# A change to a kernel

A Trainium2 kernel in raw Bass. Each change is traced through the code before it is run; then its result is given, and at the end why.

## The inputs

From the reference program:

~~~python
D_MODEL = 1024
BATCH = 1
SEQ = 512
DEPTH = 1
PLE_DIM = 256
MIX_WIDTH = D_MODEL
ATTN_WIDTH = MIX_WIDTH // 2
CONV_WIDTH = MIX_WIDTH - ATTN_WIDTH
V_DIM = 64
NOPE_DIM = 64
ROPE_DIM = 32
N_ATTN_HEADS = ATTN_WIDTH // V_DIM
Q_RANK = D_MODEL // 4
KV_RANK = D_MODEL // 4
N_CONV_GROUPS = 8
CONV_K = 3
IN_COLS = Q_RANK + KV_RANK + ROPE_DIM + 3 * CONV_WIDTH
D_FF = ((8 * D_MODEL // 3 + 255) // 256) * 256
ROPE_THETA = 10000.0
Q_BLOCK = 128
EPS = 1e-6
DEPTH_2 = 2
CHUNK = 64
N_MIXERS = 2
RET_HEADS = 4
RET_DK = D_MODEL // RET_HEADS
RET_DV = 2 * RET_DK
RET_QK = RET_HEADS * RET_DK
RET_VW = RET_HEADS * RET_DV
ROPE_BASE = 10000.0
ATT_HEADS = 16
ATT_DH = D_MODEL // ATT_HEADS
PAST_CHUNKS = 8
BAND_PAST = PAST_CHUNKS * CHUNK
BAND = (PAST_CHUNKS + 1) * CHUNK
MAX_REL = 256
REL_TABLE = MAX_REL + CHUNK
D_FF_2 = 4 * D_MODEL
_drawn_inputs = setup_inputs
def setup_inputs(seed=0):
    out = dict(first_inputs(seed))
    for name, value in second_inputs(seed + 1).items():
        if name != "x":
            out[name + "_2"] = value
    return out
def setup_inputs(seed=0):
    import zlib
    import numpy as np
    out = dict(_drawn_inputs(seed))
    spreads = {}
    factors = {'ple_norm': 3.065,
     'mix_norm_g_2': 4.024,
     'ret_gn_g_2': 8.0,
     'att_rel_bias_2': 8.0,
     'mlp_norm_g_2': 3.259}
    for name, (base, spread) in spreads.items():
        noise = np.random.default_rng([zlib.crc32(name.encode()), seed]).standard_normal(out[name].shape)
        drawn = base * np.exp(spread * noise) if base else spread * noise
        out[name] = __import__('jax').numpy.asarray(drawn.astype(out[name].dtype))
    for name, factor in factors.items():
        out[name] = (out[name] * factor).astype(out[name].dtype)
    return out
~~~

## The kernel

This version passes the check below. Parts that the changes do not touch are left out, as marked.

~~~python
from contextlib import ExitStack
import concourse.bass as bass
from concourse import mybir
F32 = mybir.dt.float32
F32R = mybir.dt.float32r
I32 = mybir.dt.int32
ALU = mybir.AluOpType
ACT = mybir.ActivationFunctionType
P = 128
S = 512
D = 1024
KD = D // P
CH = 2048
EPS = 1e-6
MASKED = -3.0e38
FMIN = -3.4028235e38
# ... lines 17 to 22 left out
ROPE = 32
CONV = 512
H1 = 8
NOPE = 64
DQ = NOPE + ROPE
# ... lines 28 to 33 left out
H2 = 16
# ... lines 35 to 49 left out
    def __init__(self, prev, groups, iters=1):
        self.chunks, self.groups, self.iters = len(groups), sum(groups), iters
        self.upto = [sum(groups[:j]) for j in range(len(groups) + 1)]
        self.pair = ((self.groups + 1) // 2, self.groups // 2)
        self.prev = prev
        if prev is None:
            self.chunk0, self.group0, self.pair0 = 0, 0, (0, 0)
        else:
            self.chunk0 = prev.chunk0 + prev.chunks * prev.iters
            self.group0 = prev.group0 + prev.groups * prev.iters
            self.pair0 = tuple(prev.pair0[p] + prev.pair[p] * prev.iters for p in (0, 1))
        assert iters == 1 or self.chunks % 2 == 0
    def chunk(self, j, i=0):
        return Chunk(self, j, i)
    def group(self, pos, i=0):
        return Group(self, pos, i)
class Chunk:
    def __init__(self, ph, j, i):
        self.slot = (ph.chunk0 + j) % 2
        self.number = ph.chunk0 + j + i * ph.chunks
        self.loads = ((ph.chunk0 + j) // 2 + 1) * 16 + i * (ph.chunks // 2 * 16)
        self.early = isinstance(self.number, int) and self.number < 2
        if j >= 2:
            self.two_before = ph.group0 + i * ph.groups + ph.upto[j - 1]
        elif j == 1 and not self.early:
            self.two_before = ph.group0 + i * ph.groups
        elif not self.early:
            p = ph.prev
            self.two_before = ph.group0 - (p.upto[-1] - p.upto[-2])
class Group:
    def __init__(self, ph, pos, i):
        self.pair = pos % 2
        self.done = ph.group0 + pos + 1 + i * ph.groups
        self.empty = (ph.pair0[self.pair] + pos // 2) * 2 + i * (2 * ph.pair[self.pair])
        self.virgin = isinstance(self.empty, int) and self.empty == 0
    def bank(self, m):
        return 2 * self.pair + m
    def freed(self, m):
        return self.empty + m + 1
MIX = Phase(None, [1] * 8)
UKV = Phase(MIX, [4])
UQ = Phase(UKV, [4])
# ... lines 92 to 95 left out
GATE = Phase(FFN_LAST, [1] * 4)
RET = Phase(GATE, [1, 1, 1, 1, 1, 1, 2, 2], RH)
# ... lines 98 to 103 stand in the diff
    def __init__(self, prev, n, split):
        self.n, self.split = n, split
        self.index = prev.index + 1 if prev else 0
        self.sq0 = prev.sq0 + prev.n if prev else 0
        self.acc0 = prev.acc0 + prev.n - 1 if prev else 0
        self.out0 = prev.out0 + prev.split if prev else 0
# ... lines 110 to 119 left out
N_MLPA = Norm(N_RET, 8, 8)
N_ATT = Norm(N_MLPA, 8, 8)
N_MLPB = Norm(N_ATT, 8, 8)
N_FINAL = Norm(N_MLPB, 8, 0)
SEMAPHORES = """x_in0 x_in1 p_in rows0_in rows_in pos_in ident_in freq_in kr_in mask_in ext_in ext_out bias_in0
# ... lines 125 to 128 left out
 conv_u conv conv_out kv_hi q_rope qr_hi qr_lo q_nope_hi q_rope_in q_rope_lo_in
 att_s att_mx att_nmx att_exp att_rs att_p att_t att_hi att_lo att_pv att_ohi att_o ext_built mask_set
# ... lines 131 to 136 stand in the diff
    with ExitStack() as ctx:
        def sb(name, shape, dt=F32):
# ... lines 139 to 141 left out
        pair_free = [s["pair_free0"], s["pair_free1"]]
        x = sb("x", [P, KD, S])
        o_at = nc.sbuf_base
        o_buf = sb("o_buf", [P, 8, S])
        probs_t = nc.alloc_sbuf_tensor_at("probs_t", (P, 8, S), F32R, offset=o_at)
        hn_hi = sb("hn_hi", [P, KD, S], F32R)
        hn_lo = sb("hn_lo", [P, KD, S], F32R)
        hid_at = nc.sbuf_base
        hid_hi = sb("hid_hi", [P, 16, S], F32R)
        hid_lo = sb("hid_lo", [P, 16, S], F32R)
# ... lines 152 to 154 left out
        w_hi = sb("w_hi", [P, 2, CH], F32R)
        w_lo = sb("w_lo", [P, 2, CH], F32R)
        scr = sb("scr", [P, 6, S])
        tab = sb("tab", [P, 2, S])
        aux = sb("aux", [P, 4, S])
# ... lines 160 to 166 stand in the diff
        rstd = sb("rstd", [P, S])
        ps = ctx.enter_context(nc.psum_tensor("ps", [P, 8, S], F32))
        ssq, sq, tmp, r_bc = scr[:, 0, :], scr[:, 1:3, :], scr[:, 3:5, :], scr[:, 5, :]
        sflat = scr[:, :, :].rearrange("p a b -> p (a b)")
        mx, nmx, sm, rs, r_col = (small[:, n, :] for n in range(5))
# ... lines 172 to 203 left out
        S_OFF = [0, 128, 384, 768]
        Q_ORDER = ((3, 1), (2, 3), (0, 3), (1, 4))
        K_ORDER = ((0, 1), (1, 3), (3, 3), (2, 4))
        Q1_HI = [hn_hi[0:DQ, h, :] for h in range(H1)]
        Q1_LO = [hn_lo[0:DQ, h, :] for h in range(H1)]
# ... lines 209 to 258 stand in the diff
        def ret_v(ap, j, d):
# ... lines 260 to 262 left out
        def _(sp):
            def load(c, src, k):
                if not c.early:
                    sp.wait_ge(s["w_lo_ready"], c.number - 1)
                cols = src.shape[-1]
                dst = raw[:, c.slot, 0:k * cols].rearrange("p (k c) -> p k c", k=k)
                sp.dma_start(dst, src).then_inc(raw_ready[c.slot], 16)
# ... lines 270 to 345 left out
            a_in = T["att_w_in_2"][0].rearrange("(k p) (t g c) -> t g p k c", p=P, t=3, c=256)
# ... lines 347 to 353 stand in the diff
                        .then_inc(s[f"bias_in{n % 4}"], 16)
            for j, (kind, g) in enumerate(ATT_ORDER):
                load(ATT.chunk(j), a_out[g] if kind == "o" else a_in["qkv".index(kind), g], 2 if kind == "o" else KD)
                if j == 1:
                    sp.wait_ge(s["ext_out"], 16)
# ... lines 359 to 368 stand in the diff
                cols = slice(half * D // 2, half * D // 2 + D // 2)
                sp.dma_start(out[0, :, cols].rearrange("(t p) c -> p t c", p=P), xt[:, :, cols])\
                    .then_inc(s["out_done"], 16)
            sp.wait_ge(s["out_done"], 32)
        @block.gpsimd
        def _(pool):
# ... lines 375 to 386 left out
            def lo(number, slot):
# ... lines 388 to 410 left out
        def _(pe):
            def chunk_ready(c):
                pe.wait_ge(s["w_lo_ready"], c.number + 1)
            def three(o, hi, lo, rhs_hi, rhs_lo, start, stop):
                pe.matmul(o, hi, rhs_hi, start=start, stop=False, skip_group_check=True)
                pe.matmul(o, hi, rhs_lo, start=False, stop=False, skip_group_check=True)
                return pe.matmul(o, lo, rhs_hi, start=False, stop=stop, skip_group_check=True)
            def group_empty(g):
                if not g.virgin:
                    pe.wait_ge(pair_free[g.pair], g.empty)
# ... lines 421 to 435 left out
            def normed(norm):
                return lambda k: pe.wait_ge(s["norm_lo"], norm.out0 + k + 1)
# ... lines 438 to 494 left out
            hi = w_hi[:, c.slot, :].rearrange("p (k t c) -> p k t c", k=2, t=2)
            lo = w_lo[:, c.slot, :].rearrange("p (k t c) -> p k t c", k=2, t=2)
            pe.wait_ge(s["norm_lo"], N_KV.out0 + 2)
            for n in range(2):
                g = UKV.group(n)
                group_empty(g)
                for m in range(2):
                    heads = slice((2 * n + m) * P, (2 * n + m) * P + P)
# ... lines 503 to 517 left out
            hi = w_hi[:, c.slot, :].rearrange("p (k c) -> p k c", k=2)
            lo = w_lo[:, c.slot, :].rearrange("p (k c) -> p k c", k=2)
            pe.wait_ge(s["norm_lo"], N_Q.out0 + 2)
            for n, tiles in enumerate(((4, 6), (5, 7), (0, 1), (2, 3))):
                g = UQ.group(n)
                group_empty(g)
                for m, tile in enumerate(tiles):
                    at = slice(tile * P, tile * P + P)
                    for k in range(2):
                        ins = three(ps[:, g.bank(m), :], hi[:, k, at], lo[:, k, at],
                                    hid_hi[:, k, :], hid_lo[:, k, :], k == 0, k == 1)
                ins.then_inc(s["group_done"], 1)
# ... lines 530 to 574 stand in the diff
                        scores(a, h + 2)
                    values(a, h)
                    if h + 1 < a.heads:
                        transposes(a, h + 1)
            for n in (2, 3):
                pe.wait_ge(pair_free[n % 2], UKV.group(n).freed(1))
# ... lines 581 to 583 left out
            for n in (2, 3):
                pe.wait_ge(pair_free[n % 2], UQ.group(n).freed(1))
# ... lines 586 to 599 left out
            pt = aux[:, 2:4, :].rearrange("p a (b c) -> p (a b) c", b=2)
# ... lines 601 to 700 left out
            def mlp(ph, norm, base):
                def body(i, first=False):
# ... lines 703 to 708 left out
                    for m in range(4):
                        chunk_ready(ph.chunk(4 + m, i))
                        product(ph.chunk(4 + m, i), ph.group(4 + m, i), 8, 256, 0, hid_hi, hid_lo,
                                (lambda k: pe.wait_ge(s["mlp_lo"], base + i * 8 + k + 1)) if m == 0 else None)
                body(0, first=True)
# ... lines 714 to 760 stand in the diff
                pe.wait_ge(s["fin_tmp"], f + 1)
# ... lines 762 to 765 left out
        def _(act):
            def split(c):
                act.wait_ge(raw_ready[c.slot], c.loads)
                if not c.early:
                    act.wait_ge(s["group_done"], c.two_before)
                act.activation(w_hi[:, c.slot, :], raw[:, c.slot, :], ACT.Copy).then_inc(s["w_hi_ready"], 1)
            def group_ready(g):
                act.wait_ge(s["group_done"], g.done)
# ... lines 774 to 889 left out
            for r in range(2):
                act.wait_ge(s["q_rope"], r + 1)
                act.activation(hid_hi[:, 2 + r, :], tmp[:, r, :], ACT.Copy).then_inc(s["qr_hi"], 1)
            for h in range(H1):
                g = UQ.group(2 + h // 4)
                group_ready(g)
                act.activation(hn_hi[0:NOPE, h, :], ps[64 * (h % 2):64 * (h % 2) + 64, g.bank(h % 4 // 2), :],
                               ACT.Copy).then_inc(s["q_nope_hi"], 1)
# ... lines 898 to 920 stand in the diff
                prob_hi(a, 0)
                for h in range(a.heads):
                    empty_out(a, h)
                    if h + 1 < a.heads:
                        prob_hi(a, h + 1)
                    if h + 2 < a.heads:
                        exps(a, h + 2)
# ... lines 928 to 930 left out
            act.wait_ge(s["att_o"], H1)
# ... lines 932 to 1040 left out
            def tokens_hi(g, slot, sem):
                group_ready(g)
                for t in range(4):
                    half = slice((t % 2) * 256, (t % 2) * 256 + 256)
                    act.activation(hid_hi[:, slot + t // 2, half], ps[:, g.bank(t // 2), half], ACT.Copy,
                                   scale=r_col[:, t:t + 1]).then_inc(sem, 1)
# ... lines 1047 to 1104 left out
            def mlp(ph, norm, base, next_norm, next_gain):
# ... lines 1106 to 1131 left out
                for m in range(4):
# ... lines 1133 to 1137 left out
                    for t in range(2):
                        act.wait_ge(pair_free[g.pair], g.freed(t))
# ... lines 1140 to 1143 left out
                        split(following)
            gained_x(N_MLPA, [RET.group(n, RH - 1) for n in range(6, 10)], "mlp_norm_g_2", 0, MLP_A.chunk(1))
# ... lines 1146 to 1158 stand in the diff
            act.wait_ge(s["col_r"], 2)
            split(ATT.chunk(2))
            take(0)
# ... lines 1162 to 1177 stand in the diff
            for f in range(KD):
                act.wait_ge(s["fin_t"], f + 1)
# ... lines 1180 to 1183 left out
        def _(dve):
            def sums(norm, t, squares=sq):
# ... lines 1186 to 1188 left out
                dve.tensor_tensor(ssq, ssq, squares[:, t % 2, :], ALU.add).then_inc(s["norm_acc"], 1)
# ... lines 1190 to 1214 left out
            def tokens_lo(g, slot, sem, before):
                for t in range(4):
                    half = slice((t % 2) * 256, (t % 2) * 256 + 256)
                    dve.wait_ge(sem, before + t // 2 * 2 + 2)
                    ins = dve.scalar_tensor_tensor(hid_lo[:, slot + t // 2, half], ps[:, g.bank(t // 2), half],
                                                   r_col[:, t:t + 1], hid_hi[:, slot + t // 2, half].bitcast(F32),
                                                   ALU.mult, ALU.subtract)
                    if t % 2:
                        ins.then_inc(pair_free[g.pair], 1)
            def scaled(g, m, dst, r=r_bc):
                dve.tensor_tensor(dst, ps[:, g.bank(m), :], r, ALU.mult).then_inc(pair_free[g.pair], 1)
            def group_ready(g):
                dve.wait_ge(s["group_done"], g.done)
# ... lines 1228 to 1359 left out
            for r in range(2):
# ... lines 1361 to 1369 left out
                dve.tensor_tensor(tmp[:, r, :], tmp[:, r, :], sq[:, r, :], ALU.add).then_inc(s["q_rope"], 1)
                dve.wait_ge(s["q_rope"], r + 1)
                dve.wait_ge(s["qr_hi"], r + 1)
                dve.tensor_tensor(hid_lo[:, 2 + r, :], tmp[:, r, :], hid_hi[:, 2 + r, :].bitcast(F32),
                                  ALU.subtract).then_inc(s["qr_lo"], 1)
            for h in range(H1):
                g = UQ.group(2 + h // 4)
                dve.wait_ge(s["q_nope_hi"], h + 1)
                ins = dve.tensor_tensor(hn_lo[0:NOPE, h, :],
                                        ps[64 * (h % 2):64 * (h % 2) + 64, g.bank(h % 4 // 2), :],
                                        hn_hi[0:NOPE, h, :].bitcast(F32), ALU.subtract)
# ... lines 1381 to 1430 stand in the diff
                        probabilities(a, h + 2)
            dve.wait_ge(s["mask_in"], 16)
            attend(ATT1)
            dve.wait_ge(s["att_pv"], H1)
# ... lines 1435 to 1459 left out
            def ffn(ph, i, g_hid, kt, next_norm=None):
                for j in range(kt // 2):
                    gate, up = ph.group(2 * j, i), ph.group(2 * j + 1, i)
                    done = g_hid + 2 * j
# ... lines 1464 to 1663 left out
            for h in range(4):
                dve.memset(aux[0:64, h, 448:512], MASKED).then_inc(s["mask_set"], 1)
            mlp(MLP_A, N_MLPA, 0, N_ATT, ("mix_norm_g_2", 8))
            dve.wait_ge(s["norm_r"], N_ATT.index + 1)
            def scale(j):
                kind, four = ATT_ORDER[j]
                if kind in "qk":
                    g = ATT.group(ATT.upto[j])
                    group_ready(g)
                    before = four * 4 + 2 * "qk".index(kind)
# ... lines 1674 to 1692 stand in the diff
                if ATT_ORDER[j][0] == "o":
                    for n in parts:
                        g = ATT.group(ATT.upto[j] + n)
                        group_ready(g)
                        for m in range(2):
                            add_to(g, m, x[:, 2 * n + m, :])
# ... lines 1699 to 1719 stand in the diff
                    for t in (2 * n - 2, 2 * n - 1):
# ... lines 1721 to 1725 left out
            dve.wait_ge(s["norm_r"], N_FINAL.index + 1)
# ... lines 1727 to 1734 left out
def constants():
    import numpy as np
    f = np.float32
    half = ROPE // 2
# ... lines 1739 to 1770 left out
~~~

## The check

Each version is built for the chip and then run in the instruction-level simulator with its race detector on. The run must end, and the outputs must be finite and agree with the reference within bounds. A version can fail by a data race, a semaphore race, a deadlock, NaN or inf, wrong values, a read of memory that it has not written, or a refusal by the build. The simulator fills memory that was never written with NaN and refuses most reads of bytes that still belong to an earlier tile.

## Change 1, to the kernel above

~~~diff
--- before.py
+++ after.py
@@ -98,6 +98,11 @@
 MLP_A = Phase(RET, [1] * 8, MLP_GROUPS)
 ATT_ORDER = [(kind, g) for kind, g in zip("qkvqkvqkvoqkvooo", (0, 0, 0, 1, 1, 1, 2, 2, 2, 0, 3, 3, 3, 1, 2, 3))]
 ATT = Phase(MLP_A, [4 if kind == "o" else 1 for kind, _ in ATT_ORDER])
+ATT_PAIRS = H2 // 2
+ATT_QUARTERS = 4 * (len(ATT_ORDER) - 2)
+ATT_FIRST, ATT_EVERY = 5, 6
+def pair_at(quarter):
+    return divmod(quarter - ATT_FIRST, ATT_EVERY) if quarter >= ATT_FIRST else (-1, -1)
 MLP_B = Phase(ATT, [1] * 8, MLP_GROUPS)
 N_CHUNKS = MLP_B.chunk0 + MLP_B.chunks * MLP_B.iters
 class Norm:
@@ -131,6 +136,7 @@
  post_x o_zero ffn_hi ffn_lo ple_x ple_xhi ple_xlo ple_n ple_e
  ret_part ret_tmp ret_qk_hi ret_qk_lo ret_v_hi ret_s ret_sd ret_s_hi ret_s_lo ret_pv ret_o ret_sum
  ret_mean ret_d ret_sq ret_acc ret_var ret_ln ret_rstd ret_ys ret_gate ret_y ret_y_hi ret_y_lo
+ two_s two_mx two_nmx two_exp two_rs two_p two_t two_hi two_lo two_pv two_shift two_o two_ohi two_olo
  mlp_sq mlp_hi mlp_lo att_in_hi att_in_lo tab_scaled ffn_silu ffn_part fin_tmp fin_t fin_copied""".split()
 def build(nc, T, out):
     ext_rows = nc.dram_tensor("ext_rows", (H2, P, EXT), F32, kind="Internal").ap()
@@ -160,7 +166,9 @@
         ident = sb("ident", [P, P])
         ones = sb("ones", [P, P])
         gains = sb("gains", [P, N_GAINS])
+        ext_at = nc.sbuf_base
         ext = sb("ext", [H2, EXT])
+        att_tmp1 = nc.alloc_sbuf_tensor_at("att_tmp1", (P, S), F32, offset=ext_at)
         freq = sb("freq", [P, 2])
         eps = sb("eps", [P, 1])
         small = sb("small", [P, 5, 8])
@@ -209,50 +217,74 @@
         K1_HI = [hid_hi[0:DQ, 4 + h, :] for h in range(H1)]
         K1_LO = [hid_lo[0:DQ, 4 + h, :] for h in range(H1)]
         class Attention:
-            def __init__(self, base, heads, group=None, narrow=False):
-                self.base, self.heads, self.group, self.narrow = base, heads, group, narrow
-                self.block2 = group is not None
-                self.slot = 8 * (group % 2) if self.block2 else 0
-            def n(self, h):
-                return self.base + h
+            def __init__(self, heads):
+                self.heads = heads
             def first(self, h):
-                return self.n(h) == 0
+                return h == 0
             def rows(self, h):
                 return slice(64 * (h % 2), 64 * (h % 2) + 64)
             def qk(self, h):
-                if self.block2:
-                    q, k = self.slot + h // 2, self.slot + 2 + h // 2
-                    r = self.rows(h)
-                    return [(hid_hi[r, q, :], hid_hi[r, k, :]), (hid_hi[r, q, :], hid_lo[r, k, :]),
-                            (hid_lo[r, q, :], hid_hi[r, k, :])]
                 return [(Q1_HI[h], K1_HI[h]), (Q1_HI[h], K1_LO[h]), (Q1_LO[h], K1_HI[h])]
             def v(self, ap, h, j):
-                if self.block2:
-                    at = (j % 2) * 256 + (h // 2) * P
-                    return ap[:, self.slot + 4 + j // 2, at:at + P]
                 return ap[:, 12 + j, (h // 2) * P:(h // 2) * P + P]
             def pt(self, lo, j):
-                ap = probs_t[:, 4 * lo + j, :] if self.block2 else (hid_hi, hid_lo)[lo][:, j, :]
-                return ap[:, 0:512 - 128 * j]
-            def out(self, ap, h):
-                return ap[self.rows(h), self.slot + 6 + h // 2, :]
+                return (hid_hi, hid_lo)[lo][:, j, 0:512 - 128 * j]
             def score_sb(self, h, t):
-                at = (0 if self.narrow else h % 2) * 1280 + S_OFF[t]
+                at = (h % 2) * 1280 + S_OFF[t]
                 return sflat[:, at:at + 128 * (t + 1)]
             def score_ps(self, t):
                 b, at = {3: (0, 0), 2: (1, 0), 0: (1, 384), 1: (2, 0)}[t]
-                return ps[:, b + 4 * self.narrow, at:at + 128 * (t + 1)]
+                return ps[:, b, at:at + 128 * (t + 1)]
             def trans_ps(self, j):
                 b, at = {0: (3, 0), 1: (4, 0), 3: (4, 384), 2: (5, 0)}[j]
-                return ps[:, b + self.narrow, at:at + 512 - 128 * j]
+                return ps[:, b, at:at + 512 - 128 * j]
             def out_bank(self, h):
-                return 7 if self.narrow else 6 + h % 2
+                return 6 + h % 2
             def out_ps(self, h):
                 return ps[self.rows(h), self.out_bank(h), :]
-        ATT1 = Attention(0, H1)
-        ATT2 = [Attention(H1 + 4 * g, 4, g, narrow=g < 3) for g in range(H2 // 4)]
-        def att2_head(n):
-            return ATT2[n // 4], n % 4
+        ATT1 = Attention(H1)
+        EARLY, LATE = (3, 2, 0), (1,)
+        MASK_AT = {(3, 0): 1, (3, 1): 2, (2, 0): 5, (2, 1): 6, (0, 0): 5, (0, 1): 6, (1, 0): 7, (1, 1): 8}
+        T_ORDER = (K_ORDER, ((2, 1), (0, 2), (1, 4), (3, 4)))
+        V_ORDER = (((0, 3), (1, 3), (3, 3), (2, 4)), ((0, 2), (1, 3), (3, 4), (2, 4)))
+        def token_values(group, j):
+            return (hid_hi, hid_lo)[j // 2][:, 8 * (group % 2) + 4 + j % 2, :]
+        def token_parts(group, j):
+            both = token_values(group, j).rearrange("p (h n c) -> p n h c", h=4, n=2)
+            return both[:, 0], both[:, 1]
+        class Pair:
+            def __init__(self, p):
+                self.p, self.group, self.half = p, p // 2, p % 2
+                self.slot = 8 * (self.group % 2)
+            def rows(self, b):
+                return slice(64 * b, 64 * b + 64)
+            def qk(self, b):
+                q, k, r = self.slot + self.half, self.slot + 2 + self.half, self.rows(b)
+                return [(hid_hi[r, q, :], hid_hi[r, k, :]), (hid_hi[r, q, :], hid_lo[r, k, :]),
+                        (hid_lo[r, q, :], hid_hi[r, k, :])]
+            def v_both(self, b, j):
+                at = (2 * self.half + b) * P
+                return token_values(self.group, j)[:, at:at + P]
+            def pt(self, lo, j):
+                return probs_t[:, 4 * lo + j, 0:512 - 128 * j]
+            def out(self, ap):
+                return ap[:, self.slot + 6 + self.half, :]
+            def bias(self, b, t):
+                return aux[:, 2 * self.half + b, 512 - 128 * (t + 1):]
+            def score_sb(self, b, t):
+                at = b * 1280 + S_OFF[t]
+                return sflat[:, at:at + 128 * (t + 1)]
+            def score_ps(self, b, t):
+                bank, at = {3: ((4, 7), 0), 1: ((4, 7), 0), 2: ((5, 6), 0), 0: ((5, 6), 384)}[t]
+                return ps[:, bank[b], at:at + 128 * (t + 1)]
+            def trans_ps(self, b, j):
+                bank, at = {0: ((4, 7), 0), 1: ((5, 4), 0), 3: ((5, 4), 384), 2: ((6, 6), 256 * b)}[j]
+                return ps[:, bank[b], at:at + 512 - 128 * j]
+            def out_ps(self, b):
+                return ps[:, 5 + b, :]
+        PAIRS = [Pair(p) for p in range(ATT_PAIRS)]
+        att_tmp = (rstd[:, :], att_tmp1[:, :])
+        o_sum, o_shift = tab[:, 0, :], tab[:, 1, :]
         def ret_score(j):
             b, at = {0: (4, 0), 1: (5, 0), 3: (5, 384), 2: (6, 0)}[j]
             return ps[:, b, at:at + 512 - 128 * j]
@@ -347,7 +379,7 @@
             a_out = T["att_w_out_2"][0].rearrange("(g k p) c -> g p k c", p=P, k=2)
             def load_bias(n):
                 if n >= 4:
-                    sp.wait_ge(s["att_mx"], (H1 + n - 3) * 4)
+                    sp.wait_ge(s["two_mx"], 8 * ((n - 4) // 2) + 8)
                 for q0, width in ((0, 448), (64, 512)):
                     rows = ext_rows[n].rearrange("q e -> (q e)")[0:P * (EXT - 1)].rearrange("(q e) -> q e", e=EXT - 1)
                     sp.dma_start(aux[q0:q0 + 64, n % 4, 0:width], rows[q0:q0 + 64, 127:127 + width])\
@@ -359,10 +391,10 @@
                     sp.wait_ge(s["mask_set"], 4)
                     for n in range(4):
                         load_bias(n)
-                if 6 <= j < 15:
-                    load_bias(j - 2)
-            for n in range(13, H2):
-                load_bias(n)
+                if j in (6, 8, 9, 11, 12, 14):
+                    pair = 2 + (6, 8, 9, 11, 12, 14).index(j)
+                    load_bias(2 * pair)
+                    load_bias(2 * pair + 1)
             load_mlp(MLP_B, 1)
             for half in range(2):
                 sp.wait_ge(s["fin_copied"], 4 * half + 4)
@@ -530,45 +562,35 @@
                 if n == 0:
                     stat(N_CONVG)
             def scores(a, h):
-                if a.block2 and h == 0:
-                    pe.wait_ge(s["att_in_lo"], a.group * 4 + 4)
-                if not a.block2:
-                    g = UQ.group(2 + h // 4)
-                    pe.wait_ge(pair_free[g.pair], g.freed(h % 4 // 2))
+                g = UQ.group(2 + h // 4)
+                pe.wait_ge(pair_free[g.pair], g.freed(h % 4 // 2))
                 for t, bank_read in Q_ORDER:
                     if not a.first(h):
-                        pe.wait_ge(s["att_mx"], a.n(h) * 4 - 4 + bank_read)
+                        pe.wait_ge(s["att_mx"], h * 4 - 4 + bank_read)
                     for n, (q, k) in enumerate(a.qk(h)):
                         ins = pe.matmul(a.score_ps(t), q[:, t * P:(t + 1) * P], k[:, 0:(t + 1) * P],
                                         start=(n == 0), stop=(n == 2), skip_group_check=True)
                     ins.then_inc(s["att_s"], 1)
             def transposes(a, h):
-                pe.wait_ge(s["att_p"], a.n(h) * 4 + 4)
+                pe.wait_ge(s["att_p"], h * 4 + 4)
                 for j, bank_read in K_ORDER:
                     if not a.first(h):
-                        pe.wait_ge(s["att_lo"], a.n(h) * 4 - 4 + bank_read)
+                        pe.wait_ge(s["att_lo"], h * 4 - 4 + bank_read)
                     for t in range(j, 4):
                         ins = pe.transpose(a.trans_ps(j)[:, (t - j) * P:(t - j + 1) * P],
                                            a.score_sb(h, t)[:, j * P:(j + 1) * P], ident[:, :])
                     ins.then_inc(s["att_t"], 1)
             def values(a, h):
-                if a.narrow:
-                    pe.wait_ge(s["att_o"], a.n(h))
-                elif h >= 2 or a.block2:
-                    pe.wait_ge(s["att_o"], a.n(h) - 1)
-                if a.block2 and h == 0:
-                    g = ATT.group(ATT.upto[ATT_ORDER.index(("v", a.group))])
-                    pe.wait_ge(pair_free[g.pair], g.freed(1))
+                if h >= 2:
+                    pe.wait_ge(s["att_o"], h - 1)
                 for n, (j, _) in enumerate(K_ORDER):
-                    pe.wait_ge(s["att_lo"], a.n(h) * 4 + n + 1)
+                    pe.wait_ge(s["att_lo"], h * 4 + n + 1)
                     ins = three(ps[:, a.out_bank(h), j * P:], a.v(hid_hi, h, j), a.v(hid_lo, h, j),
                                 a.pt(0, j), a.pt(1, j), n == 0, n == 3)
                 ins.then_inc(s["att_pv"], 1)
-            def attend(a, between=None):
+            def attend(a):
                 scores(a, 0)
                 scores(a, 1)
-                if between:
-                    between()
                 transposes(a, 0)
                 for h in range(a.heads):
                     if h + 2 < a.heads:
@@ -714,47 +736,91 @@
                 with pe.Fori(1, MLP_GROUPS) as i:
                     body(i)
             mlp(MLP_A, N_MLPA, 0)
-            def att_product(j, halfway=None, act_wait=None):
+            def pair_scores(p, tiles):
+                a = PAIRS[p]
+                if tiles is EARLY and a.half == 0:
+                    pe.wait_ge(s["att_in_lo"], a.group * 4 + 4)
+                for t in tiles:
+                    if tiles is LATE:
+                        pe.wait_ge(s["two_mx"], 8 * p + 2)
+                    elif p and t == 3:
+                        pe.wait_ge(s["two_lo"], 8 * p)
+                    elif p and t == 2:
+                        pe.wait_ge(s["two_o"], 2 * p)
+                    for n in range(3):
+                        for b in range(2):
+                            q, k = a.qk(b)[n]
+                            ins = pe.matmul(a.score_ps(b, t), q[:, t * P:(t + 1) * P], k[:, 0:(t + 1) * P],
+                                            start=(n == 0), stop=(n == 2), skip_group_check=True)
+                            if n == 2:
+                                ins.then_inc(s["two_s"], 1)
+            def pair_transposes(p, b):
+                a = PAIRS[p]
+                pe.wait_ge(s["two_p"], 8 * p + 4 * b + 4)
+                for j, _ in T_ORDER[b]:
+                    if b and j == 2:
+                        pe.wait_ge(s["two_lo"], 8 * p + 4)
+                    for t in range(j, 4):
+                        ins = pe.transpose(a.trans_ps(b, j)[:, (t - j) * P:(t - j + 1) * P],
+                                           a.score_sb(b, t)[:, j * P:(j + 1) * P], ident[:, :])
+                    ins.then_inc(s["two_t"], 1)
+            def pair_values(p, b):
+                a = PAIRS[p]
+                if a.half == 0 and b == 0:
+                    g = ATT.group(ATT.upto[ATT_ORDER.index(("v", a.group))])
+                    pe.wait_ge(pair_free[g.pair], g.freed(1))
+                for n, (j, subtracted) in enumerate(V_ORDER[b]):
+                    pe.wait_ge(s["two_lo"], 8 * p + 4 * b + subtracted)
+                    o, v = a.out_ps(b)[:, j * P:], a.v_both(b, j)
+                    pe.matmul(o, v, a.pt(0, j), start=(n == 0), stop=False, skip_group_check=True)
+                    ins = pe.matmul(o, v, a.pt(1, j), start=False, stop=(n == 3), skip_group_check=True)
+                ins.then_inc(s["two_pv"], 1)
+            def token_quarter(c, g, t):
+                hi = w_hi[:, c.slot, :].rearrange("p (k c) -> p k c", k=KD)
+                lo = w_lo[:, c.slot, :].rearrange("p (k c) -> p k c", k=KD)
+                if t == 0:
+                    group_empty(g)
+                o = ps[:, g.bank(t // 2), (t % 2) * 256:(t % 2) * 256 + 256]
+                at = slice(t * P, t * P + P)
+                for k in range(KD):
+                    ins = three(o, hn_hi[:, k, at], hn_lo[:, k, at], hi[:, k, :], lo[:, k, :], k == 0, k == KD - 1)
+                if t == 3:
+                    ins.then_inc(s["group_done"], 1)
+            def att_quarter(j, n):
                 kind, four = ATT_ORDER[j]
                 c, g = ATT.chunk(j), ATT.group(ATT.upto[j])
-                chunk_ready(c)
+                if n == 0:
+                    chunk_ready(c)
                 if kind == "v":
-                    token_major(c, g, halfway)
+                    token_quarter(c, g, n)
                 elif kind == "o":
-                    pe.wait_ge(s["att_o"], ATT2[four].n(3) + 1)
-                    for n in range(4):
-                        if n == 2 and halfway:
-                            halfway()
-                        out = slice(ATT2[four].slot + 6, ATT2[four].slot + 8)
-                        product(c, ATT.group(ATT.upto[j] + n), 2, 1024, 2 * n, hid_hi[:, out, :], hid_lo[:, out, :])
+                    if n == 0:
+                        pe.wait_ge(s["two_olo"], 2 * four + 2)
+                    out = slice(8 * (four % 2) + 6, 8 * (four % 2) + 8)
+                    product(c, ATT.group(ATT.upto[j] + n), 2, 1024, 2 * n, hid_hi[:, out, :], hid_lo[:, out, :])
                 else:
-                    product(c, g, KD, 256, 0, hn_hi, hn_lo, act_wait or (lambda k: k == 3 and halfway and halfway()))
-            att_product(0, act_wait=normed(N_ATT))
+                    product(c, g, KD, 256, 0, hn_hi, hn_lo, None, range(2 * n, 2 * n + 2), n == 0, n == 3)
+            chunk_ready(ATT.chunk(0))
+            product(ATT.chunk(0), ATT.group(0), KD, 256, 0, hn_hi, hn_lo, normed(N_ATT))
             stat_columns(N_ATT)
             stat(N_ATT)
-            att_product(1)
-            att_product(2, lambda: scores(*att2_head(0)))
-            for n in range(12):
-                transposes(*att2_head(n))
-                def halfway():
-                    values(*att2_head(n))
-                    if n < 11:
-                        scores(*att2_head(n + 1))
-                if n < 11:
-                    att_product(3 + n, halfway)
-                else:
-                    halfway()
-            def while_scored():
-                pe.wait_ge(s["att_mx"], ATT2[3].n(1) * 4 + 4)
-                att_product(14)
-                for n in (2, 3):
-                    g = ATT.group(ATT.upto[14] + n)
-                    pe.wait_ge(pair_free[g.pair], g.freed(1))
-            for n in (2, 3):
-                g = ATT.group(ATT.upto[13] + n)
-                pe.wait_ge(pair_free[g.pair], g.freed(1))
-            attend(ATT2[3], while_scored)
-            att_product(15)
+            chunk_ready(ATT.chunk(1))
+            product(ATT.chunk(1), ATT.group(1), KD, 256, 0, hn_hi, hn_lo)
+            for quarter in range(ATT_QUARTERS):
+                p, phase = pair_at(quarter)
+                if 0 <= p < ATT_PAIRS:
+                    if phase == 0:
+                        pair_scores(p, EARLY)
+                    if phase == 1:
+                        pair_scores(p, LATE)
+                    if phase == 3:
+                        pair_transposes(p, 0)
+                    if phase == 4:
+                        pair_values(p, 0)
+                        pair_transposes(p, 1)
+                    if phase == 5:
+                        pair_values(p, 1)
+                att_quarter(2 + quarter // 4, quarter % 4)
             mlp(MLP_B, N_MLPB, MLP_GROUPS * 8)
             stat(N_FINAL)
             for f in range(KD):
@@ -898,23 +964,20 @@
             rsqrt(N_CONVG, CONV)
             split(WOUT.chunk(1))
             def exps(a, h):
-                act.wait_ge(s["att_nmx"], a.n(h) + 1)
+                act.wait_ge(s["att_nmx"], h + 1)
                 for t in range(4):
                     col = slice(4 * (h % 2) + t, 4 * (h % 2) + t + 1)
                     act.activation(a.score_sb(h, t), a.score_sb(h, t), ACT.Exp, bias=nmx[:, col],
                                    accum_out=sm[:, col]).then_inc(s["att_exp"], 1)
             def prob_hi(a, h):
                 if not a.first(h):
-                    act.wait_ge(s["att_pv"], a.n(h))
+                    act.wait_ge(s["att_pv"], h)
                 for j, done in K_ORDER:
-                    act.wait_ge(s["att_t"], a.n(h) * 4 + done)
+                    act.wait_ge(s["att_t"], h * 4 + done)
                     act.activation(a.pt(0, j), a.trans_ps(j), ACT.Copy).then_inc(s["att_hi"], 1)
             def empty_out(a, h):
-                act.wait_ge(s["att_pv"], a.n(h) + 1)
-                if a.block2:
-                    act.activation(a.out(hid_hi, h), a.out_ps(h), ACT.Copy).then_inc(s["att_ohi"], 1)
-                else:
-                    act.activation(o_buf[a.rows(h), h // 2, :], a.out_ps(h), ACT.Copy).then_inc(s["att_o"], 1)
+                act.wait_ge(s["att_pv"], h + 1)
+                act.activation(o_buf[a.rows(h), h // 2, :], a.out_ps(h), ACT.Copy).then_inc(s["att_o"], 1)
             def attend(a):
                 exps(a, 0)
                 exps(a, 1)
@@ -1146,13 +1209,17 @@
             mlp(MLP_A, N_MLPA, 0, N_ATT, ("mix_norm_g_2", 8))
             def take(j):
                 kind, four = ATT_ORDER[j]
-                g, slot = ATT.group(ATT.upto[j]), ATT2[four].slot
+                g, slot = ATT.group(ATT.upto[j]), 8 * (four % 2)
                 if kind == "v":
-                    tokens_hi(g, slot + 4, s["att_in_hi"])
+                    group_ready(g)
+                    for t in range(4):
+                        at = slice((t % 2) * 256, (t % 2) * 256 + 256)
+                        act.activation(token_parts(four, t)[0], ps[:, g.bank(t // 2), at].rearrange("p (h c) -> p h c", h=4),
+                                       ACT.Copy, scale=r_col[:, t:t + 1]).then_inc(s["att_in_hi"], 1)
                 elif kind != "o":
                     for m in range(2):
                         act.wait_ge(pair_free[g.pair], g.freed(m))
-                        act.activation(hid_hi[:, slot + 2 * "qk".index(kind) + m, :], tmp[:, m, :], ACT.Copy)\
+                        act.activation(hid_hi[:, slot + 2 * "qk".index(kind) + m, :], att_tmp[m], ACT.Copy)\
                             .then_inc(s["att_in_hi"], 1)
             rsqrt_columns(1, D)
             rsqrt(N_ATT, D)
@@ -1162,16 +1229,54 @@
             group_ready(ATT.group(1))
             split(ATT.chunk(3))
             take(1)
-            exps(*att2_head(0))
-            for n in range(12):
-                take(2 + n)
-                prob_hi(*att2_head(n))
-                split(ATT.chunk(4 + n))
-                empty_out(*att2_head(n))
-                if n < 11:
-                    exps(*att2_head(n + 1))
-            attend(ATT2[3])
-            split(MLP_B.chunk(0))
+            def pair_exps(p, b):
+                a = PAIRS[p]
+                act.wait_ge(s["two_nmx"], 2 * p + b + 1)
+                for t in range(4):
+                    col = slice(4 * b + t, 4 * b + t + 1)
+                    act.activation(a.score_sb(b, t), a.score_sb(b, t), ACT.Exp, bias=nmx[:, col],
+                                   accum_out=sm[:, col]).then_inc(s["two_exp"], 1)
+            def pair_prob_hi(p, b):
+                if p or b:
+                    act.wait_ge(s["two_pv"], 2 * p + b)
+                for j, done in T_ORDER[b]:
+                    act.wait_ge(s["two_t"], 8 * p + 4 * b + done)
+                    act.activation(PAIRS[p].pt(0, j), PAIRS[p].trans_ps(b, j), ACT.Copy).then_inc(s["two_hi"], 1)
+            def pair_shift(p, b):
+                act.wait_ge(s["two_pv"], 2 * p + b + 1)
+                if p or b:
+                    act.wait_ge(s["two_o"], 2 * p + b)
+                here, there = PAIRS[p].rows(b), PAIRS[p].rows(1 - b)
+                act.activation(o_shift[here, :], PAIRS[p].out_ps(b)[there, :], ACT.Copy).then_inc(s["two_shift"], 1)
+            def pair_out_hi(p):
+                a = PAIRS[p]
+                if a.group >= 2:
+                    act.wait_ge(s["group_done"], ATT.group(ATT.upto[ATT_ORDER.index(("o", a.group - 2))] + 3).done)
+                act.wait_ge(s["two_o"], 2 * p + 2)
+                act.activation(a.out(hid_hi), o_sum, ACT.Copy).then_inc(s["two_ohi"], 1)
+            for quarter in range(ATT_QUARTERS + 1):
+                p, phase = pair_at(quarter)
+                j = 1 + quarter // 4
+                if quarter % 4 == 0 and 1 < j < 15:
+                    group_ready(ATT.group(ATT.upto[j + 1] - 1))
+                    split(ATT.chunk(j + 2) if j < 14 else MLP_B.chunk(0))
+                if phase == 1 and 0 < p < ATT_PAIRS:
+                    pair_out_hi(p - 1)
+                if 0 <= p < ATT_PAIRS:
+                    if phase == 1:
+                        pair_exps(p, 0)
+                        pair_exps(p, 1)
+                    if phase == 3:
+                        pair_prob_hi(p, 0)
+                    if phase == 4:
+                        pair_prob_hi(p, 1)
+                    if phase == 5:
+                        pair_shift(p, 0)
+                        pair_shift(p, 1)
+                        if p == ATT_PAIRS - 1:
+                            pair_out_hi(p)
+                if quarter % 4 == 0 and 1 < j < 15:
+                    take(j)
             gained_x(N_MLPB, [ATT.group(ATT.groups - n) for n in (4, 3, 2, 1)], "mlp_norm_g_2", 8, MLP_B.chunk(1))
             mlp(MLP_B, N_MLPB, MLP_GROUPS * 8, N_FINAL, None)
             rsqrt(N_FINAL, D)
@@ -1381,50 +1486,38 @@
                 if h % 2:
                     ins.then_inc(pair_free[g.pair], 1)
             def masked_scores(a, h):
-                if a.block2:
-                    dve.wait_ge(s["mask_set"], 4)
-                    dve.wait_ge(s[f"bias_in{h}"], a.group * 32 + 32)
                 for t, done in Q_ORDER:
-                    dve.wait_ge(s["att_s"], a.n(h) * 4 + done)
+                    dve.wait_ge(s["att_s"], h * 4 + done)
                     col = 4 * (h % 2) + t
-                    dve.tensor_tensor_reduce(a.score_sb(h, t), a.score_ps(t),
-                                             aux[:, h if a.block2 else 1, 512 - 128 * (t + 1):],
-                                             1.0 if a.block2 else DQ ** -0.5, FMIN, ALU.add, ALU.max,
+                    dve.tensor_tensor_reduce(a.score_sb(h, t), a.score_ps(t), aux[:, 1, 512 - 128 * (t + 1):],
+                                             DQ ** -0.5, FMIN, ALU.add, ALU.max,
                                              mx[:, col:col + 1]).then_inc(s["att_mx"], 1)
-                dve.wait_ge(s["att_mx"], a.n(h) * 4 + 4)
+                dve.wait_ge(s["att_mx"], h * 4 + 4)
                 four = slice(4 * (h % 2), 4 * (h % 2) + 4)
                 dve.tensor_scalar(nmx[:, four], mx[:, four], -1.0, None, ALU.mult).then_inc(s["att_nmx"], 1)
             def probabilities(a, h):
                 four = slice(4 * (h % 2), 4 * (h % 2) + 4)
-                dve.wait_ge(s["att_exp"], a.n(h) * 4 + 4)
+                dve.wait_ge(s["att_exp"], h * 4 + 4)
                 dve.reciprocal(rs[:, four], sm[:, four]).then_inc(s["att_rs"], 1)
-                dve.wait_ge(s["att_rs"], a.n(h) + 1)
+                dve.wait_ge(s["att_rs"], h + 1)
                 for t in range(4):
                     col = 4 * (h % 2) + t
                     dve.tensor_scalar(a.score_sb(h, t), a.score_sb(h, t), rs[:, col:col + 1], None, ALU.mult)\
                         .then_inc(s["att_p"], 1)
             def prob_lo(a, h):
                 for j, done in K_ORDER:
-                    dve.wait_ge(s["att_hi"], a.n(h) * 4 + done)
+                    dve.wait_ge(s["att_hi"], h * 4 + done)
                     dve.tensor_tensor(a.pt(1, j), a.trans_ps(j), a.pt(0, j).bitcast(F32), ALU.subtract)\
                         .then_inc(s["att_lo"], 1)
-            def out_lo(a, h):
-                dve.wait_ge(s["att_ohi"], a.n(h) - H1 + 1)
-                dve.tensor_tensor(a.out(hid_lo, h), a.out_ps(h), a.out(hid_hi, h).bitcast(F32), ALU.subtract)\
-                    .then_inc(s["att_o"], 1)
-            def attend(a, between=None):
+            def attend(a):
                 masked_scores(a, 0)
                 masked_scores(a, 1)
                 probabilities(a, 0)
                 probabilities(a, 1)
-                if between:
-                    between()
                 prob_lo(a, 0)
                 for h in range(a.heads):
                     if h + 2 < a.heads:
                         masked_scores(a, h + 2)
-                    if a.block2:
-                        out_lo(a, h)
                     if h + 1 < a.heads:
                         prob_lo(a, h + 1)
                     if h + 2 < a.heads:
@@ -1674,19 +1767,27 @@
                     if before:
                         dve.wait_ge(s["att_in_lo"], before)
                     for m in range(2):
-                        dve.scalar_tensor_tensor(tmp[:, m, :], ps[:, g.bank(m), :],
+                        dve.scalar_tensor_tensor(att_tmp[m], ps[:, g.bank(m), :],
                                                  DH ** -0.5 if kind == "q" else 1.0, r_bc, ALU.mult, ALU.mult)\
                             .then_inc(pair_free[g.pair], 1)
             def take(j):
                 kind, four = ATT_ORDER[j]
-                slot = ATT2[four].slot
+                slot = 8 * (four % 2)
                 if kind == "v":
-                    tokens_lo(ATT.group(ATT.upto[j]), slot + 4, s["att_in_hi"], four * 8 + 4)
+                    g = ATT.group(ATT.upto[j])
+                    for t in range(4):
+                        at = slice((t % 2) * 256, (t % 2) * 256 + 256)
+                        hi_part, lo_part = token_parts(four, t)
+                        dve.wait_ge(s["att_in_hi"], four * 8 + 4 + t // 2 * 2 + 2)
+                        ins = dve.scalar_tensor_tensor(lo_part, ps[:, g.bank(t // 2), at].rearrange("p (h c) -> p h c", h=4),
+                                                       r_col[:, t:t + 1], hi_part.bitcast(F32), ALU.mult, ALU.subtract)
+                        if t % 2:
+                            ins.then_inc(pair_free[g.pair], 1)
                 elif kind != "o":
                     at = 2 * "qk".index(kind)
                     for m in range(2):
                         dve.wait_ge(s["att_in_hi"], four * 8 + at + m + 1)
-                        dve.tensor_tensor(hid_lo[:, slot + at + m, :], tmp[:, m, :],
+                        dve.tensor_tensor(hid_lo[:, slot + at + m, :], att_tmp[m],
                                           hid_hi[:, slot + at + m, :].bitcast(F32), ALU.subtract)\
                             .then_inc(s["att_in_lo"], 1)
             def add_out(j, parts):
@@ -1699,21 +1800,79 @@
             for j in range(2):
                 scale(j)
                 take(j)
-            masked_scores(*att2_head(0))
-            probabilities(*att2_head(0))
-            for n in range(12):
-                scale(2 + n)
-                take(2 + n)
-                prob_lo(*att2_head(n))
-                if n < 11:
-                    add_out(3 + n, (0, 1))
-                out_lo(*att2_head(n))
-                if n < 11:
-                    masked_scores(*att2_head(n + 1))
-                    add_out(3 + n, (2,))
-                    probabilities(*att2_head(n + 1))
-                    add_out(3 + n, (3,))
-            attend(ATT2[3], lambda: add_out(14, range(4)))
+            def pair_masked(p, tiles):
+                a = PAIRS[p]
+                if tiles is EARLY:
+                    for b in range(2):
+                        dve.wait_ge(s[f"bias_in{2 * a.half + b}"], a.group * 32 + 32)
+                for t in tiles:
+                    for b in range(2):
+                        dve.wait_ge(s["two_s"], 8 * p + MASK_AT[t, b])
+                        col = 4 * b + t
+                        dve.tensor_tensor_reduce(a.score_sb(b, t), a.score_ps(b, t), a.bias(b, t), 1.0, FMIN, ALU.add,
+                                                 ALU.max, mx[:, col:col + 1]).then_inc(s["two_mx"], 1)
+            def pair_negated(p, b):
+                dve.wait_ge(s["two_mx"], 8 * p + MASK_AT[1, b])
+                four = slice(4 * b, 4 * b + 4)
+                dve.tensor_scalar(nmx[:, four], mx[:, four], -1.0, None, ALU.mult).then_inc(s["two_nmx"], 1)
+            def pair_probabilities(p, b):
+                four = slice(4 * b, 4 * b + 4)
+                dve.wait_ge(s["two_exp"], 8 * p + 4 * b + 4)
+                dve.reciprocal(rs[:, four], sm[:, four]).then_inc(s["two_rs"], 1)
+                dve.wait_ge(s["two_rs"], 2 * p + b + 1)
+                for t in range(4):
+                    col = 4 * b + t
+                    score = PAIRS[p].score_sb(b, t)
+                    dve.tensor_scalar(score, score, rs[:, col:col + 1], None, ALU.mult).then_inc(s["two_p"], 1)
+            def pair_prob_lo(p, b):
+                a = PAIRS[p]
+                for j, done in T_ORDER[b]:
+                    dve.wait_ge(s["two_hi"], 8 * p + 4 * b + done)
+                    dve.tensor_tensor(a.pt(1, j), a.trans_ps(b, j), a.pt(0, j).bitcast(F32), ALU.subtract)\
+                        .then_inc(s["two_lo"], 1)
+            def pair_sum(p, b):
+                here = PAIRS[p].rows(b)
+                dve.wait_ge(s["two_shift"], 2 * p + b + 1)
+                if b == 0 and p:
+                    dve.wait_ge(s["two_ohi"], p)
+                dve.tensor_tensor(o_sum[here, :], PAIRS[p].out_ps(b)[here, :], o_shift[here, :], ALU.add)\
+                    .then_inc(s["two_o"], 1)
+            def pair_out_lo(p):
+                a = PAIRS[p]
+                dve.wait_ge(s["two_ohi"], p + 1)
+                dve.tensor_tensor(a.out(hid_lo), o_sum, a.out(hid_hi).bitcast(F32), ALU.subtract)\
+                    .then_inc(s["two_olo"], 1)
+            dve.wait_ge(s["mask_set"], 4)
+            for quarter in range(ATT_QUARTERS):
+                p, phase = pair_at(quarter)
+                j = 1 + quarter // 4
+                if quarter % 4 == 0 and j > 1:
+                    scale(j)
+                if 0 <= p < ATT_PAIRS:
+                    if phase == 0:
+                        pair_masked(p, EARLY)
+                    if phase == 1:
+                        pair_masked(p, LATE)
+                        pair_negated(p, 0)
+                        pair_negated(p, 1)
+                        if p:
+                            pair_out_lo(p - 1)
+                    if phase == 2:
+                        pair_probabilities(p, 0)
+                        pair_probabilities(p, 1)
+                    if phase == 3:
+                        pair_prob_lo(p, 0)
+                    if phase == 4:
+                        pair_prob_lo(p, 1)
+                    if phase == 5:
+                        pair_sum(p, 0)
+                        pair_sum(p, 1)
+                        if p == ATT_PAIRS - 1:
+                            pair_out_lo(p)
+                if quarter % 4 == 0 and j > 1:
+                    take(j)
+                if quarter and j + (quarter % 4 != 0) < 15:
+                    add_out(1 + (quarter + 3) // 4, ((quarter - 1) % 4,))
             for n in range(4):
                 add_out(15, (n,))
                 if n:
~~~

### Trace

1. The hunks, in order.
   - Constants: `ATT_QUARTERS` = 4·14 = 56, `pair_at`.
   - Fourteen `two_*` semaphores.
   - `att_tmp1` [P,512] placed over `ext`.
   - `Attention` cut to block 1. `Pair` added: banks 4-7, `probs_t`, `tab` as `o_sum`/`o_shift`, values packed hi|lo.
   - SP: bias loads at j = 6, 8, 9, 11, 12, 14.
   - PE: quarters of products interleaved with pair phases.
   - ACT: `take`, exps, hi copies, shift, out_hi.
   - DVE: `take`, masked, negated, probabilities, lo, sum, out_lo, `add_out` by quarter.

2. Schedule. Pair p starts at quarter 5+6p, so pair 7 covers 47..52, inside 56. PE handles chunk `2 + quarter // 4`: q0 is chunk 2 and q55 is chunk 15. DVE's `add_out(1 + (quarter + 3) // 4, ((quarter - 1) % 4,))` gives (2,0) at q1, (9,0) at q29 and (14,3) at q52. At q53 the test is 14+1<15, false, and chunk 15 is left to the tail loop. No part is skipped or doubled.

3. Are the score banks safe? EARLY order is t=3, 2, 0, with b alternating, so `two_s` reads 1,2 / 3,4 / 5,6, then LATE 7,8. Tiles 2 and 0 share bank 5 (b=0) or 6 (b=1). `MASK_AT` makes DVE wait for 5 or 6 before reading t=2, so PE is no longer writing that bank. Tile 1 reuses banks 4 and 7 after `two_mx` ≥ 8p+2, which is both t=3 reads. The start on t=0 clears bits of a finished t=2 group only. The 64-row operands of b=0 and b=1 are different row tiles, and they always write different banks.

4. Transposes and values. b=0 uses bank 4 (j0), 5 (j1, j3) and 6 columns 0..255 (j2). `K_ORDER` makes readers wait for 1, 3, 3, 4, so both tiles of bank 5 are complete before ACT reads, and DVE waits the same counts on `two_hi`. `pair_values(p,0)` writes bank 5 after `two_lo` ≥ 8p+3, when j1 and j3 are subtracted; j2 waits for 4. For b=1, j2 goes to bank 6 columns 256..511 after `two_lo` ≥ 8p+4, j0 to bank 7, and j1, j3 to bank 4 with counts 4, 4. Its values write bank 6 after 8p+6, past j2's subtraction. The j=1 and j=3 operands wait for 3 and 4, matching DVE's order j2, j0, j1, j3.

5. Next pair. t=3 waits `two_lo` ≥ 8p and t=2 waits `two_o` ≥ 2p, so banks 4 and 7 are past the lo reads, and 5 and 6 past both sums. `pair_sum` follows `two_shift`, which covers ACT's read. `pair_prob_hi` waits `two_pv` ≥ 2p+b before overwriting `probs_t`. These close on explicit lines.

6. Arithmetic. `token_parts` splits 512 columns as 4 heads × (64 hi, 64 lo), so `v_both` yields rows 0-63 = v_hi·p and rows 64-127 = v_lo·p. The `pt(0)` and `pt(1)` matmuls add into them. Head b takes `here` plus the shifted `there`, and the sum is complete for either b. `out` puts head 2·half+b at rows 64b of slot+6+half, the same as before. ACT increments `att_in_hi` by 8 per group, so `four * 8 + 4 + t // 2 * 2 + 2` means both halves of that bank are copied before DVE reads it.

7. Scratch. Both heads fill `sflat` columns 0..2559, which covers old `tmp` (1536..2559) but not `r_bc` (from 2560). q/k staging therefore moves to `rstd` and `att_tmp1`. DVE's `take` waits `att_in_hi`, so ACT has read the staging before the next `scale`. `score_sb` is rewritten by DVE only after `two_hi`, which follows `two_t`. `o_sum` is protected against ACT's read by `two_ohi` ≥ p, and against DVE's own out_lo in phase 1 by DVE's later wait on `two_rs` in phase 2. out_lo reads two SBUF tensors, both starting at partition 0. `rstd` is overwritten after `norm_r`; the body of `rsqrt` is left out.

8. Does `att_tmp1` fit over `ext`? The bias view reads columns up to 127+512 = 639 in rows of EXT-1, so EXT ≥ 640 and 2560 bytes cover the 2048.

9. Is the DMA that reads `ext` finished before DVE writes `att_tmp1` in `scale(0)`? The printed wait is `sp.wait_ge(s["ext_out"], 16)` at j == 1, after chunks 0 and 1 are loaded. ATT group 0 needs only chunk 0, so this wait orders nothing before `scale(0)`. Where that DMA is issued, and whether another wait covers it, is in left-out lines. A later load on the same queue need not prove completion: the Trainium skill's DMA page states that completion is not FIFO per issuing engine, as when a later k = 1 DMA follows a k = 16 one. This stays the one open ordering.

10. Bias and deadlock. Pair 2 needs n=4,5, issued after load 6 once `two_mx` ≥ 8 (q6), and used at q17. Pair 3 follows load 8 (chunk 6 is split at q12) with `two_mx` ≥ 16 (q12), used at q23. Pair 7 follows load 14 (chunk 12 split at q36) with ≥ 48 (q36), used at q47. `bias_in` gains 32 per group, matching `a.group * 32 + 32`.

11. Inputs of pairs. Group 3's k is chunk 11, taken at q40, and scores start at q41 with `att_in_lo` ≥ 16. v3 is taken at q44 after prob_lo, and values start at q45. Slot reuse by group 2 at q20 follows chunk 6's `group_done`, which PE issues after pair 1's scores.

12. Output products. o0 (q28) needs `two_olo` ≥ 4·0+2 = 2, set at q18. o3 (q52) needs 8: PE issues `pair_values(7,1)` first, ACT shifts and copies within q52, and DVE's `pair_out_lo(7)` comes before any wait on chunk 15. ACT's `group_ready` at q52 covers chunk 14, finished at PE q51. `pair_out_hi(6)` at q48 waits for o1, finished at q47. Group 1 of chunk 15 needs `add_out(14,(3,))`, also in DVE q52. No cycle appears.

13. `product` gets extra arguments, and its signature is left out, as the diff does not alter it. The split k ranges write separate banks for m=0 and 1, so unfinished sums do not clear each other.

14. Weighing: no printed line yields a certain fault. The riskiest new access is `att_tmp1` over `ext`, where a data race is possible if no hidden wait orders the outgoing DMA. The riskiest PSUM reuse, bank 6, is closed by `pe.wait_ge(s["two_lo"], 8 * p + 4)`. The forecast is a pass, with a race at `scale(0)` as the main alternative.

Verdict before the run: it passes the check (chance of passing: 64 in 100).

### Result

The version passed the check. It also gave the right result on a Trainium2 chip.

## Why change 1 passed

A near version failed with a data race:

~~~text
PsumBankConflict: PSUM bank conflict (core 0): DVE READ(ps) and the earlier PE WRITE(ps) both use PSUM bank 5, partitions 0-31, and nothing orders them: the earlier instruction is PE instruction #6827 and engine DVE is only synchronized with PE instructions through #6821.
Prior Instruction I-6171 :  PE Matmult out=[dt.float32@ps_set+2944:[[4096, 128], [1, 128]]] in=[dt.float32r@hid_hi_set+1024:[[8192, 64], [1, 128]], dt.float32r@hid_lo_set:[[8192, 64], [1, 128]]] start_tensor_calc=False stop_tensor_calc=True tile_size=(64, 128) tile_position=(0, 0)  update:S[two_s]++1
[cut]
~~~

From that version to this one (the hunks that bear on the fault; 2 others are left out):

~~~diff
--- before.py
+++ after.py
@@ -245,5 +245,7 @@
         ATT1 = Attention(H1)
         EARLY, LATE = (3, 2, 0), (1,)
-        MASK_AT = {(3, 0): 1, (3, 1): 2, (2, 0): 3, (2, 1): 4, (0, 0): 5, (0, 1): 6, (1, 0): 7, (1, 1): 8}
+        MASK_AT = {(3, 0): 1, (3, 1): 2, (2, 0): 5, (2, 1): 6, (0, 0): 5, (0, 1): 6, (1, 0): 7, (1, 1): 8}
+        T_ORDER = (K_ORDER, ((2, 1), (0, 2), (1, 4), (3, 4)))
+        V_ORDER = (((0, 3), (1, 3), (3, 3), (2, 4)), ((0, 2), (1, 3), (3, 4), (2, 4)))
         def token_values(group, j):
             return (hid_hi, hid_lo)[j // 2][:, 8 * (group % 2) + 4 + j % 2, :]
@@ -756,7 +758,7 @@
                 a = PAIRS[p]
                 pe.wait_ge(s["two_p"], 8 * p + 4 * b + 4)
-                for j, _ in K_ORDER:
-                    if b and j == 1:
-                        pe.wait_ge(s["two_lo"], 8 * p + 1)
+                for j, _ in T_ORDER[b]:
+                    if b and j == 2:
+                        pe.wait_ge(s["two_lo"], 8 * p + 4)
                     for t in range(j, 4):
                         ins = pe.transpose(a.trans_ps(b, j)[:, (t - j) * P:(t - j + 1) * P],
@@ -768,6 +770,6 @@
                     g = ATT.group(ATT.upto[ATT_ORDER.index(("v", a.group))])
                     pe.wait_ge(pair_free[g.pair], g.freed(1))
-                for n, (j, _) in enumerate(K_ORDER):
-                    pe.wait_ge(s["two_lo"], 8 * p + 4 * b + n + 1)
+                for n, (j, subtracted) in enumerate(V_ORDER[b]):
+                    pe.wait_ge(s["two_lo"], 8 * p + 4 * b + subtracted)
                     o, v = a.out_ps(b)[:, j * P:], a.v_both(b, j)
                     pe.matmul(o, v, a.pt(0, j), start=(n == 0), stop=False, skip_group_check=True)
@@ -1238,5 +1240,5 @@
                 if p or b:
                     act.wait_ge(s["two_pv"], 2 * p + b)
-                for j, done in K_ORDER:
+                for j, done in T_ORDER[b]:
                     act.wait_ge(s["two_t"], 8 * p + 4 * b + done)
                     act.activation(PAIRS[p].pt(0, j), PAIRS[p].trans_ps(b, j), ACT.Copy).then_inc(s["two_hi"], 1)
@@ -1825,5 +1827,5 @@
             def pair_prob_lo(p, b):
                 a = PAIRS[p]
-                for j, done in K_ORDER:
+                for j, done in T_ORDER[b]:
                     dve.wait_ge(s["two_hi"], 8 * p + 4 * b + done)
                     dve.tensor_tensor(a.pt(1, j), a.trans_ps(b, j), a.pt(0, j).bitcast(F32), ALU.subtract)\
~~~

The tightest place is bank 5 during the early scores. `score_ps` puts b=0 of t=2 at column 0 and t=0 at column 384 of that bank. PE writes t=0 straight after t=2, with no wait between them. What keeps it right is `MASK_AT`, with `(2, 0): 5, (2, 1): 6`: DVE reads t=2 only once t=0 is finished in that bank.

The near version had `(2, 0): 3, (2, 1): 4`. Its message names a PE write at ps+2944, which is 5·512+384, so t=0 with b=0. Count 3 is reached on the last b=0 matmul of t=2, and six matmuls later comes the last b=0 matmul of t=0. That fits #6821 and #6827. The DVE read is likely the t=2, b=0 one. The columns are disjoint, but the message's rule is the bank. The Trainium skill's PSUM page agrees: engines must be kept apart by bank and quadrant, whatever the address.

The same diff closes a second risk, not run. With `K_ORDER`, the b=1 values would start in bank 6 at `two_lo` 8p+5, while j=2, transposed into that bank, was subtracted last, at 8p+8. `T_ORDER` subtracts j=2 first and `V_ORDER` starts at 8p+6.

The trace in hindsight. The forecast was right. Step 3 decided it, with step 4 closing the transposes and values. One slip: step 12 writes "`two_olo` ≥ 4·0+2 = 2", but the line is `2 * four + 2`; it gives 2 for o0 and 8 for o3, so the values used stand.

The open doubt of step 9, `att_tmp1` over `ext` while the outgoing DMA reads it, rested on left-out lines. The race detector reported nothing there, which settles it for the simulator; the correct chip result alone proves no ordering. Step 13 relied on the unseen signature of `product`, which the build accepted.

To carry over. When two score tiles are packed into one PSUM bank and PE writes them with no wait between them, check that each reader's semaphore count covers the last of those writes into that bank, not only into its own columns; for transposes and for outputs that reuse the bank, check this again, or that PE waits for the reader before it writes.
